# Two transformer blocks: recurrent, attention, product-key expert and feed-forward layers

A Trainium2 kernel in Tile, and a series of changes to it. Each change is traced through the code, then its result is given.

The kernel keeps the residual stream `X` in SBUF with features on partitions and tokens on the free axis. A `Stream` object loads weight blocks by DMA and splits each into a high and a low F32R part, and `mm3` sums three TensorE products per chunk into a PSUM bank. Norm statistics come from squares on ScalarE and GpSimd, column sums through TensorE and a reciprocal root in `rsq`, and `spread` turns them into rows that scale the evicted sums. `linear_g` generators are interleaved with attention and recurrence steps, and `later` and `tick` postpone work that follows an eviction. Pools give tiles their slots, and Tile's tracked dependencies order the engines; `tc.add_manual_dep` orders the function-table loads as well.

## The inputs

The reference program's inputs, by name, type and shape:

~~~text
x: float32 [1, 256, 1024]
mem: float32 [1, 256, 1024]
mix_norm_g: float32 [1, 1024]
w_in: float32 [1, 1024, 3592]
conv_w: float32 [1, 4, 1024]
conv_b: float32 [1, 1024]
igate_b: float32 [1, 4]
fgate_b: float32 [1, 4]
mlstm_norm_g: float32 [1, 512]
sb_norm_g: float32 [1, 512]
w_out: float32 [1, 1024, 1024]
xattn_norm_g: float32 [1, 1024]
mem_norm_g: float32 [1, 1024]
xattn_wq: float32 [1, 1024, 1024]
xattn_wkv: float32 [1, 1024, 2048]
xattn_wo: float32 [1, 1024, 1024]
ffn_norm_g: float32 [1, 1024]
peer_wq: float32 [1, 1024, 2048]
peer_subkeys: float32 [1, 8, 2, 128, 128]
peer_u: float32 [1, 16384, 1024]
peer_v: float32 [1, 16384, 1024]
final_norm_g: float32 [1024]
meta_tokens_2: float32 [16, 1024]
attn_norm_w_2: float32 [2, 1024]
ffn_norm_w_2: float32 [2, 1024]
mix_w_in_2: float32 [1, 1024, 3592]
conv_a_w_2: float32 [1, 3, 512]
dn_conv_w_2: float32 [1, 4, 1536]
dn_a_log_2: float32 [1, 4]
dn_dt_bias_2: float32 [1, 4]
dn_norm_w_2: float32 [1, 128]
mix_w_out_2: float32 [1, 1024, 1024]
swa_wq_2: float32 [1, 1024, 1024]
swa_wk_2: float32 [1, 1024, 256]
swa_wv_2: float32 [1, 1024, 256]
swa_q_norm_w_2: float32 [1, 64]
swa_k_norm_w_2: float32 [1, 64]
swa_sinks_2: float32 [1, 16]
swa_wo_2: float32 [1, 1024, 1024]
ffn_w_up_2: float32 [2, 1024, 5632]
ffn_conv_w_2: float32 [2, 3, 2816]
ffn_w_down_2: float32 [2, 2816, 1024]
~~~

## The kernel

This version passes the check below. Parts that the changes do not touch are left out, as marked.

~~~python
from contextlib import ExitStack
import numpy as np
import concourse.bass as bass
import concourse.tile as tile
from concourse import mybir
from concourse._compat import with_exitstack
import concourse._compat as _compat
def _quiet(msg, *args, **kwargs):
    kwargs.pop("level", None)
_compat.warn_once_per_call_stack = _quiet
_compat.log.warn_once_per_call_stack = _quiet
try:
    bass.log.warn_once_per_call_stack = _quiet
except Exception:
    pass
F32 = mybir.dt.float32
F32R = mybir.dt.float32r
F16 = mybir.dt.float16
BF16 = mybir.dt.bfloat16
U32 = mybir.dt.uint32
AF = mybir.ActivationFunctionType
OP = mybir.AluOpType
AX = mybir.AxisListType
PSUM = bass.MemoryType.PSUM
D = 1024
KC = 8
# ... lines 27 to 29 left out
NMETA = 16
EPS = 1e-6
BIG = 1.0e30
FF = 22
GB = 16
SPLIT_OUT1, SPLIT_XO, SPLIT_MIX, SPLIT_SWA = (3, 7), (3, 4, 6), (3, 4), (2, 5)
LAG, MIXR, TKR, DLR = 2, 1.05, 1.65, 4
EXPAT = "DDP"
NNOP = 0
PAT_QK, PAT_QKV = "DP", "DPP"
WB, AHEAD = 3, 1
GSCALE = 4096.0
EXPLN = "natural_log_exp_and_others"
PAR = {}
_np = 0
for _n, _c in [("mix_g", 8), ("xattn_g", 8), ("mem_g", 8), ("ffn_g", 8), ("final_g", 8),
               ("conv_w", 32), ("conv_b", 8), ("ig_b", 1), ("fg_b", 1), ("mlstm_g", 4), ("sb_g", 4),
               ("attn0_g", 8), ("attn1_g", 8), ("ffn0_g", 8), ("ffn1_g", 8), ("conva_w", 12),
# ... lines 48 to 51 left out
NPAR = _np
# ... lines 53 to 107 left out
PHASES = [("u", 0, 64), ("u", 64, 96), ("v", 0, 32), ("u", 96, 128), ("v", 32, 64), ("v", 64, 128)]
CONST1, AT1, CONSTM, ATM, CONST2, AT2 = _consts()
def _kparts(m, first, *cuts, kc=KC):
    first, cuts = min(first, m), (0, *cuts, kc)
    o = [(i, a, b) for a, b in zip(cuts, cuts[1:]) for i in range(first)]
    return o + [(i, 0, kc) for i in range(first, m)]
UP_ORDER = [0] + [x for c in range(1, FF) for x in (2 * c, 2 * c - 1)] + [2 * FF - 1]
@with_exitstack
def tile_two_blocks(ctx, tc, ws, xT, memT, metaT, par_d, wsm_d, subk_d, c1_d, cm_d, c2_d, out, dumps=None):
    nc = tc.nc
    dumps = dumps or {}
    V, G, A, PE = nc.vector, nc.gpsimd, nc.scalar, nc.tensor
    def dump(name, ap, dst=None):
        if name in dumps:
            d = dumps[name]
            nc.sync.dma_start(d if dst is None else dst(d), ap)
    cp = ctx.enter_context(tc.tile_pool(name="cp", bufs=1))
    wp = ctx.enter_context(tc.tile_pool(name="wp", bufs=1))
    xp = ctx.enter_context(tc.tile_pool(name="xp", bufs=1))
    par = cp.tile([128, NPAR], F32, name="par")
    raw0 = wp.tile([128, GB, 128], F32, name="raw", bufs=3)
    X = xp.tile([128, KC, T2], F32, name="X")
    X1 = X[:, :, NMETA:]
    early = PAR["conv_w"]
    def operands(T):
        return tuple(xp.tile([128, KC, T2], F32R, name=n, bufs=1)[:, :, :T] for n in ("xnh", "xnl"))
# ... lines 134 to 139 left out
    c1 = cp.tile([128, CONST1.shape[1]], F32, name="c1")
    wsm = cp.tile([128, KC, 16], F32, name="wsm")
    def C1(n, p=128):
        o, w = AT1[n]
        return c1[:p, o:o + w]
    def P(n, i=0, w=1, p=128):
        return par[:p, PAR[n] + i:PAR[n] + i + w]
# ... lines 147 to 150 left out
    def after(a, b):
        tc.add_manual_dep(a.ins, b.ins.name,
                          mybir.DependencyInfo(mybir.DependencyClass.NoSync, mybir.DependencyReason.DATA),
                          reason="order of the function tables")
    def act(o, i, f, **k):
        want = sets.get(f)
        if want and want != table["cur"]:
            ld = A.preload_act_table_set(want)
            for g in table["group"]:
                after(ld, g)
            table.update(cur=want, group=[], load=ld)
        r = A.activation(o, i, f, **k)
        if want:
            after(r, table["load"])
            table["group"].append(r)
        return r
    class Stream:
# ... lines 168 to 171 left out
        def tile(self):
            g, r = divmod(len(self.tiles) * 8, GB)
            if r == 0:
                if g == 0:
                    self.raw = raw0
                else:
                    self.raw = wp.tile([128, GB, 128], F32, name="raw", bufs=3)
                    self.dma = nc.sync.dma_start(self.raw, ws[g])
            s = self.raw[:, r:r + 8]
            hi = wp.tile([128, 8, 128], F32R, name="whi", bufs=WB)
            lo = wp.tile([128, 8, 128], F32R, name="wlo", bufs=WB)
            if not self.tiles:
                for z in range(0, 8, 2):
                    A.activation(hi[:, z:z + 2], s[:, z:z + 2], AF.Copy)
                    self.last = V.tensor_sub(lo[:, z:z + 2], s[:, z:z + 2], hi[:, z:z + 2].bitcast(F32))
                self.tiles.append((hi, lo))
                return
            A.activation(hi, s, AF.Copy)
            e = G if self.pat[len(self.tiles) % len(self.pat)] == "P" else V
            r = e.tensor_sub(lo, s, hi.bitcast(F32))
            if e is V:
                self.last = r
            self.tiles.append((hi, lo))
        def block(self):
            i, r = divmod(self.n, 8)
            self.n += 1
            while len(self.tiles) < min(i + 1 + AHEAD, ws.shape[0] * GB // 8):
                self.tile()
            hi, lo = self.tiles[i]
            return hi[:, r], lo[:, r]
    W = Stream()
    cur = {}
    def lbank():
        return cur["L"].tile([128, 512], F32, name="ps")
    def pbank(n=128):
        return cur["A"].tile([128, 512], F32, name="pa")[:n]
    def mm3(ps, wh, wl, xh, xl, start, stop, **k):
        PE.matmul(ps, wh, xh, start=start, stop=False, **k)
        PE.matmul(ps, wh, xl, start=False, stop=False, **k)
        PE.matmul(ps, wl, xh, start=False, stop=stop, **k)
    pend = []
    def later(n, f):
        pend.append([n, f])
    def tick(all=False):
        now = list(pend)
        pend.clear()
        for p in now:
            p[0] -= 1
            if p[0] <= 0 or all:
                p[1]()
            else:
                pend.append(p)
        if all and pend:
            tick(True)
    def linear_g(n, xa, T, evict, kc=KC, parts=None, pre=()):
        open_ps = {}
        pre, held = list(pre), []
# ... lines 229 to 247 left out
    def run(g):
        for _ in g:
            pass
    def linear(*a, **k):
        run(linear_g(*a, **k))
# ... lines 253 to 268 left out
    def chain(*g):
        for x in g:
            yield from x
    def scaled(xs, gain, T, to=None):
        hi, lo = to or operands(T)
        for k in range(KC):
            A.activation(hi[:, k], xs[:, k], AF.Identity, bias=0.0, scale=gain[:, k:k + 1])
            V.scalar_tensor_tensor(lo[:, k], xs[:, k], gain[:, k:k + 1], hi[:, k].bitcast(F32), op0=OP.mult,
                                   op1=OP.subtract)
        return hi, lo
    def rsq(x, n, pool, shape, name, bufs=1, r=None):
        r = pool.tile(shape, F32, name=name, bufs=bufs) if r is None else r
        y = pool.tile(shape, F32, name=name + "y", bufs=1)
        p = shape[0]
        act(r, x, AF.Ln, bias=C1("eps", p), scale=1.0 / n)
        act(r, r, AF.Exp, scale=-0.5)
        A.activation(y, r, AF.Square, scale=(0.5 / n) ** 0.5)
        V.scalar_tensor_tensor(y, x, n * EPS, y, op0=OP.add, op1=OP.mult)
        V.scalar_tensor_tensor(r, y, 1.5, r, op0=OP.subtract, op1=OP.mult, reverse0=True)
        return r
    def sq_sum(xs, T):
        acc = xp.tile([128, T2], F32, name="acc", bufs=1)[:, :T]
        for k in range(KC):
            sq = xp.tile([128, T2], F32, name="sq", bufs=2)[:, :T] if k else acc
            if k % 2:
                G.tensor_mul(sq, xs[:, k], xs[:, k])
            else:
                A.activation(sq, xs[:, k], AF.Square)
            if k:
                V.tensor_add(acc, acc, sq)
        return acc
    def col_sums(acc, tiles, bank, o=0, first=True):
        for i, (t0, t1) in enumerate(tiles):
            PE.matmul(bank[:t1 - t0, o + i:o + i + 1], acc[:, t0:t1], ones[:, :1], start=first and i == 0,
                      stop=True, skip_group_check=True)
    def stats(xs, T, tiles, pool, name):
        acc = sq_sum(xs, T)
        rc = pool.tile([128, len(tiles)], F32, name=name + "c")
        rb = pool.tile([128, T], F32, name=name + "b")
        def cols():
            pc = pbank()
            col_sums(acc, tiles, pc)
            rsq(fill_cols(pc, tiles, pool, name), D, pool, [128, len(tiles)], name, r=rc)
        return rc, rb, [cols, lambda: spread(rc, tiles, rb)]
    def fill_cols(pc, tiles, pool, name):
        if all(t1 - t0 == 128 for t0, t1 in tiles):
            return pc[:, :len(tiles)]
        x = pool.tile([128, len(tiles)], F32, name=name + "x")
# ... lines 317 to 321 left out
    def spread(r, tiles, rb):
        ps = pbank()
        for i, (t0, t1) in enumerate(tiles):
            n = t1 - t0
            PE.matmul(ps[:, t0:t1], r[:n, i:i + 1].to_broadcast([n, 128]), C1("ident", n)[:, :n], start=True, stop=True)
        A.activation(rb, ps[:, :rb.shape[1]], AF.Copy)
    TT1 = [(0, 128), (128, 256)]
    TT2 = [(16, 144), (144, 272), (0, 16)]
    TT3 = [(2, 130), (130, 258), (0, 2)]
    def split_to(hi, lo, x):
        A.activation(hi, x, AF.Copy)
        V.tensor_sub(lo, x, hi.bitcast(F32))
    with tc.tile_pool(name="b1", bufs=1) as bp, tc.tile_pool(name="psL", bufs=3, space=PSUM) as psL, \
            tc.tile_pool(name="psA", bufs=5, space=PSUM) as psA:
        cur.update(L=psL, A=psA)
        kT = bp.tile([128, KC, T1], F32, name="kT")
        vT = bp.tile([128, 2, D], F32, name="vM")
        with tc.tile_pool(name="mix", bufs=1) as mp:
            xa = scaled(X1, P("mix_g", 0, 8), T1)
            nc.sync.dma_start(c1, c1_d)
            _, rb, pre = stats(X1, T1, TT1, mp, "r")
            qk = mp.tile([128, KC, T1], F32, name="qk")
            so = mp.tile([128, 4, T1], F32, name="so")
            def ev_qk(m, ps):
                xpad = mp.tile([128, 3 + T1], F32, name="xpad", bufs=2)
                G.memset(xpad[:, :3], 0.0)
                V.tensor_mul(xpad[:, 3:], ps, rb)
                y = mp.tile([128, T1], F32, name="cy", bufs=2)
# ... lines 350 to 352 left out
                s = mp.tile([128, T1], F32, name="cs", bufs=2)
                act(s, y, AF.Sigmoid)
                G.tensor_mul(qk[:, m], y, s)
            def ev_o(m, ps):
                V.tensor_mul(so[:, m], ps, rb)
                act(so[:, m], so[:, m], AF.Sigmoid)
            vm = mp.tile([128, 2, 512], F32, name="vm")
            vs = mp.tile([128, 2, 512], F32, name="vs")
            def ev_v(dst, scale):
                def f(m, ps):
                    t = mp.tile([128, T1], F32, name="vt", bufs=2)
                    V.tensor_mul(t, ps, scale)
                    def flip():
                        pt = pbank()
                        for tt in range(2):
                            PE.transpose(pt[:, tt * 128:(tt + 1) * 128], t[:, tt * 128:(tt + 1) * 128], ident)
                        A.activation(dst[:, :, m * 128:(m + 1) * 128], pt[:, :T1].rearrange("p (a b) -> p a b", a=2), AF.Copy)
# ... lines 370 to 374 left out
            cm = mp.tile([128, CONSTM.shape[1]], F32, name="cm")
            memX = mp.tile([128, KC, T1], F32, name="memX")
            with tc.issue_after(W.dma.ins):
# ... lines 378 to 380 left out
                nc.sync.dma_start(X[:, :, :NMETA], metaT)
            def CM(n, p=128):
                o, w = ATM[n]
                return cm[:p, o:o + w]
            idb, mbig, mstr = (mp.tile([128, w], BF16, name=n) for n, w in (("idb", 128), ("mbig", 384), ("mstr", 384)))
            for d, s in ((idb, ident), (mbig, CM("mbig")), (mstr, CM("mstr"))):
                G.tensor_copy(d, s)
            wsh = cp.tile([128, KC, 16], F32R, name="wsh")
            wsl = cp.tile([128, KC, 16], F32R, name="wsl")
            split_to(wsh, wsl, wsm)
            W.pat = PAT_QK
            run(qk_gen)
            W.pat = "DDP"
            dump("qk", qk)
            linear(4, xa, T1, ev_o)
            dump("so", so)
            gp = lbank()
# ... lines 398 to 401 left out
            def row(name):
                return mp.tile([4, T1], F32, name=name)
# ... lines 404 to 407 left out
            qs = mp.tile([128, 4, T1], F32, name="qs")
            ks = mp.tile([128, 4, T1], F32, name="ks")
            linear(4, xa, T1, lambda m, ps: V.scalar_tensor_tensor(qs[:, m], ps, 0.125, rb, op0=OP.mult, op1=OP.mult))
            linear(4, xa, T1, lambda m, ps: V.tensor_mul(ks[:, m], ps, rb))
            xm = scaled(memX, P("mem_g", 0, 8), T1,
                        [mp.tile([128, KC, T1], F32R, name=n) for n in ("xmh", "xml")])
# ... lines 414 to 426 left out
            V.tensor_add(nm, bb, Mr)
            act(nm, nm, AF.Exp, scale=-1.0)
            ccol = mp.tile([128, 8], F32, name="ccol")
            mixh = mp.tile([128, KC, T1], F32R, name="mixh", tag="memX")
            mixl = mp.tile([128, KC, T1], F32R, name="mixl")
            def normed(c, raw, ones_m, n, gain):
                sq = mp.tile([128, T1], F32, name="hsq", bufs=3)
                G.tensor_mul(sq, raw, raw)
                def rest():
                    ps = pbank()
                    PE.matmul(ps[:, :T1], ones_m, sq, start=True, stop=True)
                    r = rsq(ps[:, :T1], n, mp, [128, T1], "hr", 2)
                    t = mp.tile([128, T1], F32, name="hx", bufs=2)
                    V.scalar_tensor_tensor(t, raw, gain, r, op0=OP.mult, op1=OP.mult)
                    split_to(mixh[:, c], mixl[:, c], t)
                later(1, rest)
            nums = so
# ... lines 444 to 451 left out
            def m_gate(h):
# ... lines 453 to 457 left out
                w = mp.tile([128, 384], F32, name="mw", bufs=2)
# ... lines 459 to 498 left out
            def s_logits(h):
                c, hh = divmod(h, 2)
                r = slice(64 * hh, 64 * hh + 64)
                pz = pbank()
                PE.matmul(pz[:, :384], idb, mstr, start=True, stop=False, skip_group_check=True)
                PE.matmul(pz[:, :T1], ks[r, c, :128], qs[r, c], start=False, stop=True, skip_group_check=True)
                PE.matmul(pz[:, T1:384], ks[r, c, 128:], qs[r, c, 128:], start=False, stop=True, skip_group_check=True)
                a = mp.tile([128, 384], F32, name="sba", bufs=2)
                A.activation(a, pz[:, :384], AF.Abs)
                act(a, a, AF.Exp, scale=-1.0)
                act(a, a, AF.Ln, bias=1.0)
                V.scalar_tensor_tensor(a, pz[:, :384], 0.0, a, op0=OP.max, op1=OP.add)
                sl[h] = pz, a
            def s_scan(h):
                pz, sp = sl[h]
                PE.matmul(pz[:, :T1], CM("negu"), sp[:, :T1], start=False, stop=True, skip_group_check=True)
                PE.matmul(pz[:, T1:384], CM("negu"), sp[:, T1:], start=False, stop=True, skip_group_check=True)
                PE.matmul(pz[:, 128:T1], CM("negones"), sp[:, T1:], start=False, stop=True, skip_group_check=True)
                w = mp.tile([128, 384], F32, name="sbw", bufs=2)
                act(w, pz[:, :384], AF.Exp)
                sl[h] = w
            def s_sum(h):
                c, hh = divmod(h, 2)
                r = slice(64 * hh, 64 * hh + 64)
                w = sl.pop(h)
                if hh == 0:
                    sl["po"] = pbank()
                po = sl["po"]
                PE.matmul(po[r, :T1], vs[:, 0, h * 64:(h + 1) * 64], w[:, :T1], start=True, stop=False,
                          skip_group_check=True)
                PE.matmul(po[r, 128:T1], vs[:, 1, h * 64:(h + 1) * 64], w[:, T1:], start=False, stop=True,
                          skip_group_check=True)
                if hh:
                    o = mp.tile([128, T1], F32, name="sbo", bufs=2)
                    A.activation(o, po[:, :T1], AF.Copy)
                    dump("sbo", o, lambda d: d[:, c])
                    normed(c, o, C1("bd64"), 64, P("sb_g", c))
            linear(4, xa, T1, ev_v(vs, rb))
            dump("vs", vs)
            mem_lin = chain(linear_g(8, xm, T1, lambda m, ps: V.tensor_mul(kT[:, m], ps, rbm)),
                            linear_g(8, xm, T1, ev_v(vT, rbm)))
            both(chain(linear_g(4, xa, T1, ev_v(vm, rb)), mem_lin), turns(slots(8, [s_logits, s_scan, s_sum]), mlstm()), MIXR)
            tick(True)
            dump("vm", vm)
            dump("kT", kT)
            dump("vM", vT)
            def add_to(xs):
                return lambda m, ps: V.tensor_add(xs[:, m], xs[:, m], ps)
            linear(8, (mixh, mixl), T1, add_to(X1), parts=_kparts(8, *SPLIT_OUT1))
            dump("x1", X1)
        with tc.tile_pool(name="xat", bufs=1) as mp:
            xa = scaled(X1, P("xattn_g", 0, 8), T1)
            rc, _, pre = stats(X1, T1, TT1, mp, "r")
            rcs = mp.tile([128, 2], F32, name="rcs")
            def scale_cols():
                pre[0]()
                V.tensor_scalar(rcs, rc, 1.0 / 16, None, op0=OP.mult)
            qT = mp.tile([128, KC, T1], F32, name="qT")
            oh = mp.tile([128, KC, T1], F32R, name="oh")
            ol = mp.tile([128, KC, T1], F32R, name="ol")
            xs = {}
            def x_soft(h):
                for tt in range(2):
# ... lines 562 to 565 left out
                    st = mp.tile([128, 4], F32, name="xst", bufs=4)
                    V.reduce_max(st[:, 0:1], pl[:, :T1], axis=AX.X)
                    V.tensor_scalar(st[:, 1:2], st[:, 0:1], rcs[:, tt:tt + 1], -1.0, op0=OP.mult, op1=OP.mult)
                    e = mp.tile([128, T1], F32, name="xe", bufs=4)
# ... lines 570 to 573 left out
            def x_flip(h):
# ... lines 575 to 579 left out
                pt = mp.tile([128, 512], F32, name="xpt", bufs=2)
# ... lines 581 to 592 left out
            def ev_xq(m, ps):
                A.activation(qT[:, m], ps, AF.Copy)
                if m % 2:
                    h = m // 2
                    if h < 3:
                        later(1, lambda: x_soft(h))
                    else:
                        x_soft(h)
                    later(2 if h < 3 else 3, lambda: x_flip(h))
                    later(3 if h < 3 else 5, lambda: x_sum(h))
            linear(8, xa, T1, ev_xq, pre=[scale_cols])
            linear(8, (oh, ol), T1, add_to(X1), parts=_kparts(8, *SPLIT_XO))
            dump("x2", X1)
    with tc.tile_pool(name="pe", bufs=1) as mp, tc.tile_pool(name="psY", bufs=1, space=PSUM) as psY, \
            tc.tile_pool(name="psG", bufs=2, space=PSUM) as psG, tc.tile_pool(name="psU", bufs=2, space=PSUM) as psU:
        cur.update(L=psU, A=psG)
        def asub():
            return mp.tile([128, 32, T1], F32, name="as", bufs=3)
        nh, nl = operands(T1)
        i1T = mp.tile([128, T1], F16, name="i1T")
        i2T = mp.tile([128, T1], F16, name="i2T")
        gT = mp.tile([128, 2, T1], F16, name="gT")
        iom = mp.tile([128, 128, 8], F16, name="iom")
        V.tensor_copy(iom, C1("iota").unsqueeze(2).to_broadcast([128, 128, 8]))
        iota = C1("iota")
        ys = [psY.tile([128, 512], F32, name=f"y{b}") for b in range(4)]
        a0 = asub().rearrange("p a b -> p (a b)")
# ... lines 620 to 634 left out
        with tc.tile_pool(name="pq", bufs=1) as tp:
            xa = scaled(X1, P("ffn_g", 0, 8), T1, [tp.tile([128, KC, T1], F32R, name=n) for n in ("xqh", "xql")])
            _, prb, pre = stats(X1, T1, TT1, tp, "pr")
            pss = {}
            def ev_pq(hp, ps):
                q = tp.tile([128, T1], F32, name="pt", bufs=3)
                V.tensor_mul(q, ps, prb)
                def score():
                    for tt in range(2):
# ... lines 644 to 647 left out
                        if hp % 4 == 3:
                            A.activation(sc[:, tt, hp - 3:hp + 1], pss[tt].rearrange("p (a b) -> p a b", a=4), AF.Copy)
                later(1, score)
                if 2 <= hp < 2 + KC:
                    k = hp - 2
                    t = tp.tile([128, T1], F32, name="pt", bufs=3)
                    V.scalar_tensor_tensor(t, X1[:, k], P("ffn_g", k), prb, op0=OP.mult, op1=OP.mult)
                    split_to(nh[:, k], nl[:, k], t)
            linear(16, xa, T1, ev_pq, pre=pre)
            tick(True)
        with tc.tile_pool(name="tk", bufs=1) as tp:
            def pace(r):
                after(r, W.last)
            def top16(vals, idx, src, n):
                s2 = tp.tile([128, 128], F32, name="s2", bufs=2)
# ... lines 663 to 667 left out
            PAIRS = [(a, 1, 16 // (a + 1)) for a in range(5)] + [(5, 3, 2), (8, 8, 1)]
            NCAND = 50
            fin = {}
            def topk(tt):
                top = tp.tile([128, 16, 16], F32, name="top")
                idx = tp.tile([128, 16, 16], U32, name="idx")
# ... lines 674 to 676 left out
                idf = tp.tile([128, 16, 16], F32, name="idf")
# ... lines 678 to 681 left out
                cv = tp.tile([128, 8, NCAND], F32, name="cv")
                ce = tp.tile([128, 8, NCAND], F32, name="ce")
# ... lines 684 to 692 left out
                best = tp.tile([128, 8, 16], F32, name="best")
                pos = tp.tile([128, 8, 16], U32, name="pos")
# ... lines 695 to 697 left out
                psf = tp.tile([128, 8, 16], F16, name="psf")
                V.tensor_copy(psf, pos)
                ex = tp.tile([128, 8, 16], F32, name="ex")
                W.pat = EXPAT
                hits = {}
                for h in range(9):
                    if h < 8:
                        eq = tp.tile([128, NCAND, 2, 8], F16, name="eq", bufs=2)
# ... lines 706 to 708 left out
                        hits[h] = tp.tile([128, 16, NCAND], F32, name="hit", bufs=2)
# ... lines 710 to 716 left out
                eu = tp.tile([128, 128], U32, name="eu")
                i1 = tp.tile([128, 128], U32, name="i1")
                f1 = tp.tile([128, 128], F32, name="f1", bufs=2)
                f2 = tp.tile([128, 128], F32, name="f2", bufs=2)
# ... lines 721 to 728 left out
                g = tp.tile([128, 8, 16], F32, name="gt", bufs=2)
                V.tensor_sub(g, best, best[:, :, 0:1].to_broadcast([128, 8, 16]))
                act(g, g, AF.Exp)
                gs = tp.tile([128, 16], F32, name="gs")
# ... lines 733 to 752 left out
        with tc.tile_pool(name="pg", bufs=1) as tp:
            R, NB = 64, 8
            def gates(r):
                for t0 in range(0, T1, NB):
                    ts = slice(t0, t0 + NB)
                    p1 = tp.tile([128, 128, NB], F16, name="p1", bufs=4)
                    V.tensor_tensor(p1, iom, i1T[:, ts].unsqueeze(1).to_broadcast([128, 128, NB]), op=OP.is_equal)
                    eq = tp.tile([128, R, NB], F16, name="eq", bufs=2)
                    V.tensor_tensor(eq, iom[:, R * r:R * r + R], i2T[:, ts].unsqueeze(1).to_broadcast([128, R, NB]),
                                    op=OP.is_equal)
                    q = tp.tile([128, 2, R, NB], F16, name="q", bufs=4)
# ... lines 764 to 774 left out
            def vphase(i0, i1):
                for i in range(i0, i1):
                    if i % 2 == 0:
                        s = subs[i // 32][:, i % 32:i % 32 + 2]
                        hh = tp.tile([128, 2, T1], F32R, name="hh", bufs=2)
                        hl = tp.tile([128, 2, T1], F32R, name="hl", bufs=2)
# ... lines 781 to 792 left out
            for m in range(KC):
                V.scalar_tensor_tensor(X1[:, m], ys[m // 2][:, (m % 2) * T1:(m % 2 + 1) * T1], 1.0 / GSCALE, X1[:, m],
                                       op0=OP.mult, op1=OP.add)
            dump("x3", X1)
    with tc.tile_pool(name="b2", bufs=1) as bp:
        banks = ExitStack()
        def split_banks(n):
            banks.close()
            cur.update(L=banks.enter_context(tc.tile_pool(name="psL2", bufs=n, space=PSUM)),
                       A=banks.enter_context(tc.tile_pool(name="psA2", bufs=8 - n, space=PSUM)))
        split_banks(3)
        c2 = bp.tile([128, CONST2.shape[1]], F32, name="c2")
        nc.sync.dma_start(c2, c2_d)
        def C2(n, p=128):
            o, w = AT2[n]
            return c2[:p, o:o + w]
# ... lines 809 to 812 left out
        def ffn(l):
            T, N, xs, tiles = (T2, T2, X, TT2) if l == 0 else (T3, T1, X[:, :, NMETA - 2:], TT3)
            with tc.tile_pool(name=f"ffn{l}", bufs=1) as mp:
                xa = scaled(xs, P(f"ffn{l}_g", 0, 8), T)
                _, rb, pre = stats(xs, T, tiles, mp, "r")
                fh = mp.tile([128, FF, N], F32R, name="fh")
                fl = mp.tile([128, FF, N], F32R, name="fl")
                sil = {}
                pad = 2 if l == 0 else 0
                def gate(c, ps):
                    xpad = mp.tile([128, pad + T], F32, name="xpad", bufs=2)
                    if pad:
                        G.memset(xpad[:, :2], 0.0)
                    V.tensor_mul(xpad[:, pad:], ps, rb)
                    y = mp.tile([128, N], F32, name="cy", bufs=2)
                    conv(y, xpad, 3, N, f"fconv{l}", 3 * c)
                    s = mp.tile([128, N], F32, name="cs", bufs=3)
                    act(s, y, AF.Silu)
                    G.tensor_mul(s, s, rb[:, T - N:])
                    sil[c] = s
                def val(c, ps):
                    y = mp.tile([128, N], F32, name="cz", bufs=2)
                    V.tensor_mul(y, ps, sil.pop(c))
                    split_to(fh[:, c], fl[:, c], y)
                vx = tuple(x[:, :, T - N:] for x in xa)
                def ev_up(i, ps):
                    c, isv = divmod(UP_ORDER[i], 2)
                    (val if isv else gate)(c, ps)
                linear(2 * FF, lambda i: vx if UP_ORDER[i] % 2 else xa, T=lambda i: N if UP_ORDER[i] % 2 else T,
                       evict=ev_up, pre=pre)
                linear(KC, (fh, fl), N, add_to(X if l == 0 else X1), kc=FF)
        with tc.tile_pool(name="m0", bufs=1) as mp:
            gg = mp.tile([128, 8], F32, name="gg")
            V.tensor_mul(gg, P("final_g", 0, 8), P("attn0_g", 0, 8))
            XM = X[:, :, :NMETA]
            xa = xh, xl = operands(T2)
            xmt = mp.tile([128, KC, NMETA], F32, name="xmt")
            V.tensor_mul(xmt, XM, P("attn0_g", 0, 8).unsqueeze(2).to_broadcast([128, KC, NMETA]))
            split_to(xh[:, :, :NMETA], xl[:, :, :NMETA], xmt)
            scaled(X1, gg, T1, (xh[:, :, NMETA:], xl[:, :, NMETA:]))
            gin = mp.tile([128, 4, T2], F32, name="gin")
            gout = mp.tile([128, 4, T2], F32, name="gout")
            sq8 = [x[:, k, :T1] for x in (gin, gout) for k in range(4)]
            for k in range(KC):
                if k % 2:
                    G.tensor_mul(sq8[k], X1[:, k], X1[:, k])
                else:
                    A.activation(sq8[k], X1[:, k], AF.Square)
            fg2 = mp.tile([128, 8, 2], F32, name="fg2")
            V.memset(fg2, 1.0)
            V.tensor_mul(fg2[:, :, 1], P("final_g", 0, 8), P("final_g", 0, 8))
            sqm = mp.tile([128, KC, NMETA], F32, name="sqm")
            accm = mp.tile([128, NMETA], F32, name="accm")
            V.tensor_mul(sqm, XM, XM)
            V.reduce_sum(accm, sqm.rearrange("p k t -> p t k"), axis=AX.X)
            rfc = mp.tile([128, 5], F32, name="rfc")
            rf, rc = rfc[:, :2], rfc[:, 2:]
            rb, rbf, rb2 = (mp.tile([128, t], F32, name=n) for n, t in (("rb", T2), ("rbf", T1), ("rb2", T2)))
            def norm_cols():
                pc = pbank()
                for k in range(KC):
                    for i, (t0, t1) in enumerate(TT1):
                        PE.matmul(pc[:, 2 * i:2 * i + 2], sq8[k][:, t0:t1], fg2[:, k], start=k == 0 and i == 0,
                                  stop=k == KC - 1, skip_group_check=True)
                col_sums(accm, [(0, NMETA)], pc, 4, False)
                x5 = mp.tile([128, 5], F32, name="x5")
                V.memset(x5, 1.0)
                V.tensor_copy(x5[:, :4].rearrange("p (a b) -> p b a", a=2), pc[:, :4].rearrange("p (b a) -> p b a", b=2))
                V.tensor_copy(x5[:NMETA, 4:5], pc[:NMETA, 4:5])
                ea = mp.tile([128, 2], F32, name="x5e")
                V.tensor_scalar(ea, x5[:, :2], EPS, D * EPS * EPS - D * EPS, op0=OP.mult, op1=OP.add)
                V.tensor_add(x5[:, 2:4], x5[:, 2:4], ea)
                rsq(x5, D, mp, [128, 5], "rfc", r=rfc)
            def norm_rows():
                spread(rc, TT2, rb)
                spread(rf, TT1, rbf)
                V.tensor_mul(rb2, rb, rb)
            zs = mp.tile([128, 4, T2], F32, name="zs")
            qkv = mp.tile([128, 12, T2], F32, name="qkv")
            pq = pbank()
            def ev_qkv(m, ps):
                xpad = mp.tile([128, 3 + T2], F32, name="xpad", bufs=2)
                G.memset(xpad[:, :3], 0.0)
                V.tensor_mul(xpad[:, 3:], ps, rb)
                y = mp.tile([128, T2], F32, name="cy", bufs=2)
                conv(y, xpad, 4, T2, "dnconv_w", 4 * m)
                act(qkv[:, m], y, AF.Silu)
                if m < 8:
                    sq = mp.tile([128, T2], F32, name="sqq", bufs=3)
# ... lines 902 to 914 left out
            for k in range(KC):
                V.scalar_tensor_tensor(X1[:, k], X1[:, k], P("final_g", k), rbf, op0=OP.mult, op1=OP.mult)
            dump("x4", X1)
            ba = mp.tile([128, 3, 8], F32, name="ba")
            V.memset(ba, 0.0)
            nx = mp.tile([128, 3, 8], F32, name="nx")
            V.memset(nx, 1.0)
            pg = pbank(8)
            for k in range(KC):
                mm3(pg[:, :T2], wsh[:, k, 8:], wsl[:, k, 8:], xa[0][:, k], xa[1][:, k], k == 0, k == KC - 1)
            gr = mp.tile([8, T2], F32, name="gr")
            A.activation(gr, pg[:, :T2], AF.Copy)
            pb = pbank()
            for i, (t0, t1) in enumerate(TT2):
                n = t1 - t0
                PE.transpose(pb[:n, 8 * i:8 * i + 8], gr[:, t0:t1], C1("ident", 8)[:, :8])
                V.tensor_scalar(ba[:n, i], pb[:n, 8 * i:8 * i + 8], rc[:n, i:i + 1], None, op0=OP.mult)
                V.tensor_copy(nx[:n, i], pq[:n, 8 * i:8 * i + 8])
            beta = mp.tile([128, 3, 4], F32, name="beta")
            act(beta, ba[:, :, :4], AF.Exp, scale=-1.0)
            V.tensor_scalar(beta, beta, 1.0, None, op0=OP.add)
            V.reciprocal(beta, beta)
            nr = rsq(nx.rearrange("p a b -> p (a b)"), 1, mp, [128, 24], "nr").rearrange("p (a b) -> p a b", b=8)
            V.tensor_scalar(nr[:, :, :4], nr[:, :, :4], 128.0 ** -0.5, None, op0=OP.mult)
            nbr = mp.tile([128, 3, 4], F32, name="nbr")
            V.scalar_tensor_tensor(nbr, nr[:, :, 4:], -1.0, beta, op0=OP.mult, op1=OP.mult)
            ga = mp.tile([128, 3, 4], F32, name="ga")
            gy = mp.tile([128, 3, 4], F32, name="gy")
            ea = mp.tile([128, 4], F32, name="ea")
            act(ea, P("a_log", 0, 4), AF.Exp)
            V.tensor_add(gy, ba[:, :, 4:], P("dt_b", 0, 4).unsqueeze(1).to_broadcast([128, 3, 4]))
            A.activation(ga, gy, AF.Abs)
            act(ga, ga, AF.Exp, scale=-1.0)
            act(ga, ga, AF.Ln, bias=1.0)
            V.scalar_tensor_tensor(ga, gy, 0.0, ga, op0=OP.max, op1=OP.add)
            V.scalar_tensor_tensor(ga, ga, -1.0, ea.unsqueeze(1).to_broadcast([128, 3, 4]), op0=OP.mult, op1=OP.mult)
            mh = mp.tile([128, KC, T2], F32R, name="mh")
            ml = mp.tile([128, KC, T2], F32R, name="ml")
            def v4(ps, n):
                return ps.rearrange("p (h t) -> p h t", h=4)[:, :, :n]
            def t4(name, n, w, bufs=2):
                return mp.tile([n, 4, w], F32, name=name, bufs=bufs)
            def k4(name, i, n, w):
                return t4(f"{name}{i}", n, w, 1)
            def over(x, n, w):
                return x.unsqueeze(1).to_broadcast([n, 4, w])
            def along(x, n, w):
                return x.unsqueeze(2).to_broadcast([n, 4, w])
            st = {}
            def prep(i):
# ... lines 965 to 972 left out
                col = mp.tile([128, 4, 4], F32, name="col", bufs=3)
# ... lines 974 to 1006 left out
                AT = k4("AT", i, n, n)
                V.tensor_mul(AT, v4(pk, n), dm)
                yield
                XT, XM = k4("XT", i, n, n), k4("XM", i, n, n)
# ... lines 1011 to 1034 left out
            def invert(i, l):
# ... lines 1036 to 1040 left out
                M = t4("lm", n, n)
# ... lines 1042 to 1045 left out
                Y = t4("Y", n, n)
# ... lines 1047 to 1059 left out
            def step(i, S, first, last):
# ... lines 1061 to 1094 left out
                ss = mp.tile([n, 4], F32, name="oss", bufs=2)
# ... lines 1096 to 1117 left out
            def ev_ah(m, ps):
                xpad = mp.tile([128, 3 + T2], F32, name="xpad", bufs=2)
                G.memset(xpad[:, :2], 0.0)
                V.tensor_mul(xpad[:, 2:2 + T2], ps, gin[:, m])
                y = mp.tile([128, T2], F32, name="cy", bufs=2)
                conv(y, xpad, 3, T2, "conva_w", 3 * m)
                V.tensor_mul(y, y, gout[:, m])
                split_to(mh[:, m], ml[:, m], y)
            both(chain(linear_g(4, xa, T2, ev_z), linear_g(4, xa, T2, lambda m, ps: V.tensor_mul(gin[:, m], ps, rb2)),
                       linear_g(4, xa, T2, lambda m, ps: V.tensor_mul(gout[:, m], ps, rb)),
                       linear_g(4, xa, T2, ev_ah)), delta(), DLR)
            tick(True)
            linear(KC, (mh, ml), T2, add_to(X), parts=_kparts(8, *SPLIT_MIX))
            dump("h1", X)
        ffn(0)
        dump("h2", X)
        split_banks(2)
        with tc.tile_pool(name="m1", bufs=1) as mp:
            xa = scaled(X, P("attn1_g", 0, 8), T2)
            rc, _, pre = stats(X, T2, TT2, mp, "r")
            rsq2 = mp.tile([128, 3], F32, name="rsq2")
            rc8 = mp.tile([128, 3], F32, name="rc8")
            rc2, rc2s, rc28 = (mp.tile([2, 1], F32, name=n) for n in ("rc2", "rc2s", "rc28"))
            def more_cols():
                V.scalar_tensor_tensor(rsq2, rc, 1.0 / 64, rc, op0=OP.mult, op1=OP.mult)
                V.tensor_scalar(rc8, rc, 0.125, None, op0=OP.mult)
                pt = pbank()
                PE.matmul(pt[:2, 0:1], C1("ident", 16)[:, 14:16], rc[:16, 2:3], start=True, stop=True)
# ... lines 1146 to 1148 left out
            kTs = mp.tile([128, 2, T2], F32, name="kTs")
            vt = mp.tile([128, 3, 256], F32, name="vt")
            qTs = mp.tile([128, KC, T3], F32, name="qTs")
            oh = mp.tile([128, KC, T3], F32R, name="oh")
            ol = mp.tile([128, KC, T3], F32R, name="ol")
            eps = C1("eps")
            def head_sq(ps, T):
                sq = mp.tile([128, T2], F32, name="sqh", bufs=3)
                A.activation(sq[:, :T], ps, AF.Square)
                return sq
            def head_cols(sq, tiles, w):
# ... lines 1160 to 1163 left out
                x = mp.tile([128, 3, 2], F32, name="hcx", bufs=2)
# ... lines 1165 to 1170 left out
            def ev_k2(m, ps):
                raw = mp.tile([128, T2], F32, name="raw2", bufs=4)
# ... lines 1173 to 1188 left out
            def ev_v2(m, ps):
                t = mp.tile([128, T2], F32, name="raw2", bufs=4)
                A.activation(t, ps, AF.Copy)
                def flip():
                    pt = pbank()
                    for i, (t0, t1) in enumerate(TT2):
                        n = t1 - t0
                        PE.transpose(pt[:n, 128 * i:128 * i + 128], t[:, t0:t1], ident)
                        V.tensor_scalar(vt[:n, i, 128 * m:128 * m + 128], pt[:n, 128 * i:128 * i + 128], rc[:n, i:i + 1],
                                        None, op0=OP.mult)
                later(1, flip)
            linear(2, xa, T2, ev_v2)
            SPAN = [(0, 144, "msk0"), (144, 272, "msk1")]
            rs, sts, pos = {}, {}, {}
            def heads(hd):
                j, hh = divmod(hd, 2)
                return j, hh, slice(64 * hh, 64 * hh + 64), j // 4
            def soft(hd):
                j, hh, rr, kc = heads(hd)
                if hh == 0:
                    sc = mp.tile([128, 2, 2], F32, name="scl", bufs=3)
                    V.tensor_mul(sc, rs[j][:, :2], rc8[:, :2].unsqueeze(2).to_broadcast([128, 2, 2]))
                    sts[j, "sc"] = sc
                sc = sts[j, "sc"]
                pl = pbank()
                lg = mp.tile([128, 416], F32, name="lg", bufs=4)
                s4 = mp.tile([128, 4, 2], F32, name="sst", bufs=4)
                sk = P("sinks", hd)
                for s, (o, w, mk) in enumerate(SPAN):
                    t0 = 2 + 128 * s
                    PE.matmul(pl[:, o:o + w], qTs[rr, j, t0:t0 + 128], kTs[rr, kc, :w], start=True, stop=True)
                    V.tensor_tensor_reduce(lg[:, o:o + w], pl[:, o:o + w], C2(mk)[:, :w], 1.0, -3.0e38, OP.add, OP.max,
                                           s4[:, 0, s:s + 1])
                V.tensor_mul(s4[:, 1], s4[:, 0], sc[:, :, hh])
                V.tensor_scalar(s4[:, 1], s4[:, 1], sk, -1.0, op0=OP.max, op1=OP.mult)
                for s, (o, w, mk) in enumerate(SPAN):
                    act(lg[:, o:o + w], lg[:, o:o + w], AF.Exp, bias=s4[:, 1, s:s + 1], scale=sc[:, s, hh:hh + 1],
                        accum_out=s4[:, 2, s:s + 1])
                act(s4[:, 3], s4[:, 1], AF.Exp, bias=sk)
                V.tensor_add(s4[:, 2], s4[:, 2], s4[:, 3])
                V.reciprocal(s4[:, 2], s4[:, 2])
                for s, (o, w, mk) in enumerate(SPAN):
                    V.tensor_scalar(lg[:, o:o + w], lg[:, o:o + w], s4[:, 2, s:s + 1], None, op0=OP.mult)
                sts[hd] = lg
            def flip(hd):
                lg = sts.pop(hd)
                pm = pbank(16)
                PE.transpose(pm[:, 0:128], lg[:, 0:16], ident)
                PE.transpose(pm[:, 128:256], lg[:, 144:160], ident)
                pb = pbank()
                PE.transpose(pb[:, 0:128], lg[:, 16:144], ident)
                PE.transpose(pb[:, 128:256], lg[:, 160:288], ident)
                PE.transpose(pb[:, 256:384], lg[:, 288:416], ident)
                pmS = mp.tile([16, T1], F32, name="pmS", bufs=3)
                pbS = mp.tile([128, 384], F32, name="pbS", bufs=3)
                A.activation(pmS, pm[:, :T1], AF.Copy)
                A.activation(pbS, pb[:, :384], AF.Copy)
                sts[hd] = pmS, pbS
            def gather(hd):
                j, hh, rr, kc = heads(hd)
                pmS, pbS = sts.pop(hd)
                if hh == 0:
                    pos[j] = pbank()
                po = pos[j]
                vc = slice(64 * (2 * kc + hh), 64 * (2 * kc + hh) + 64)
                PE.matmul(po[rr, :T1], vt[:16, 2, vc], pmS, start=True, stop=False, skip_group_check=True)
                PE.matmul(po[rr, :T1], vt[:, 0, vc], pbS[:, :256], start=False, stop=False, skip_group_check=True)
                PE.matmul(po[rr, 128:T1], vt[:, 1, vc], pbS[:, 256:], start=False, stop=True, skip_group_check=True)
                if hh:
                    split_to(oh[:, j, 2:], ol[:, j, 2:], pos.pop(j)[:, :T1])
            def early():
                pl = [pbank(2) for _ in range(2)]
                lg = mp.tile([2, 8, 2, 16], F32, name="elg")
                es = mp.tile([2, 3, 16], F32, name="ees")
# ... lines 1263 to 1267 left out
                def wide(x):
                    return x.unsqueeze(2).to_broadcast([2, 16, 16])
# ... lines 1270 to 1288 left out
                eT = mp.tile([16, 32], F32, name="eT")
# ... lines 1290 to 1308 left out
            for s in range(16 + LAG + 1):
# ... lines 1310 to 1315 left out
                if 13 <= s <= 15:
                    next(ge)
                if 0 <= s - LAG < 16:
                    flip(s - LAG)
                if s >= 16 and s - 16 < SPLIT_SWA[0]:
                    next(go)
                if s > LAG:
                    gather(s - LAG - 1)
            run(go)
            dump("h3", X)
        split_banks(3)
        ffn(1)
        banks.close()
        for k in range(0, KC, 2):
            nc.sync.dma_start(out[:, k:k + 2], X1[:, k:k + 2])
def _blocks(w, split=None):
    k, m = w.shape
    b = w.reshape(k // 128, 128, m // 128, 128).transpose(2, 0, 1, 3)
    if split:
        return np.concatenate([b[i, k0:k1] for i, k0, k1 in _kparts(m // 128, *split)], 0)
    return b.reshape(-1, 128, 128)
def _cols(v):
    return v.reshape(-1, 128).T
def _fm(x):
    return x.T.reshape(-1, 128, x.shape[0]).transpose(1, 0, 2)
_SWA_ORDER = [h for j in range(4) for h in (j, 4 + j)] + [h for j in range(4) for h in (8 + j, 12 + j)]
def layout(a):
# ... lines 1343 to 1367 left out
    def put(n, v):
        par[:v.shape[0], PAR[n]:PAR[n] + v.shape[1]] = v
    def cw(w):
        j, c = w.shape
        return w.T.reshape(c // 128, 128, j).transpose(1, 0, 2).reshape(128, -1)
# ... lines 1373 to 1385 left out
    put("a_log", np.tile(a["dn_a_log_2"][0][None], (128, 1)))
    put("dt_b", np.tile(a["dn_dt_bias_2"][0][None], (128, 1)))
    put("swaq_g", np.tile(a["swa_q_norm_w_2"][0], 2)[:, None])
    put("swak_g", np.tile(a["swa_k_norm_w_2"][0], 2)[:, None])
    put("sinks", np.tile(a["swa_sinks_2"][0][_SWA_ORDER][None], (128, 1)))
# ... lines 1391 to 1395 left out
def kernel(**inputs):
# ... lines 1397 to 1401 left out
    for n, v in arr.items():
        arrays[f"in_{n}_dram"] = v
        args[n] = nc.dram_tensor(f"in_{n}_dram", v.shape, mybir.dt.from_np(v.dtype), kind="ExternalInput").ap()
    args["out"] = nc.dram_tensor("out_0_dram", (128, KC, T1), F32, kind="ExternalOutput").ap()
# ... lines 1406 to 1411 left out
~~~

## The check

Each version is built for the chip and then run in the instruction-level simulator with its race detector on. The run must end, and the outputs must be finite and agree with the reference within bounds. A version can fail by a data race (a PSUM bank conflict among them), a semaphore race, a deadlock, NaN or inf, wrong values, a read of memory that it has not written, or a refusal by the build. The simulator fills memory that was never written with NaN and refuses most reads of bytes that still belong to an earlier tile. Tile gives a tile its slot at its first write; tiles of one tag take their slots in the order in which the code first writes them, while other ready work may be reordered; a deadlock over slots is found when the kernel is built.

## Change 1, to the kernel above

~~~diff
--- before.py
+++ after.py
@@ -286,14 +286,14 @@
         V.scalar_tensor_tensor(y, x, n * EPS, y, op0=OP.add, op1=OP.mult)
         V.scalar_tensor_tensor(r, y, 1.5, r, op0=OP.subtract, op1=OP.mult, reverse0=True)
         return r
-    def sq_sum(xs, T):
-        acc = xp.tile([128, T2], F32, name="acc", bufs=1)[:, :T]
+    def sq_sum(xs, T, scale=None, pool=xp):
+        acc = pool.tile([128, T2], F32, name="acc", bufs=1)[:, :T]
         for k in range(KC):
             sq = xp.tile([128, T2], F32, name="sq", bufs=2)[:, :T] if k else acc
-            if k % 2:
+            if scale is None and k % 2:
                 G.tensor_mul(sq, xs[:, k], xs[:, k])
             else:
-                A.activation(sq, xs[:, k], AF.Square)
+                A.activation(sq, xs[:, k], AF.Square, **({} if scale is None else {"scale": scale[:, k:k + 1]}))
             if k:
                 V.tensor_add(acc, acc, sq)
         return acc
@@ -850,14 +850,14 @@
             V.tensor_mul(xmt, XM, P("attn0_g", 0, 8).unsqueeze(2).to_broadcast([128, KC, NMETA]))
             split_to(xh[:, :, :NMETA], xl[:, :, :NMETA], xmt)
             scaled(X1, gg, T1, (xh[:, :, NMETA:], xl[:, :, NMETA:]))
-            gin = mp.tile([128, 4, T2], F32, name="gin")
-            gout = mp.tile([128, 4, T2], F32, name="gout")
-            sq8 = [x[:, k, :T1] for x in (gin, gout) for k in range(4)]
+            mh = mp.tile([128, KC, T2], F32R, name="mh")
+            ml = mp.tile([128, KC, T2], F32R, name="ml")
+            sq8 = mh[:, :, :T1].bitcast(F32)
             for k in range(KC):
                 if k % 2:
-                    G.tensor_mul(sq8[k], X1[:, k], X1[:, k])
+                    G.tensor_mul(sq8[:, k], X1[:, k], X1[:, k])
                 else:
-                    A.activation(sq8[k], X1[:, k], AF.Square)
+                    A.activation(sq8[:, k], X1[:, k], AF.Square)
             fg2 = mp.tile([128, 8, 2], F32, name="fg2")
             V.memset(fg2, 1.0)
             V.tensor_mul(fg2[:, :, 1], P("final_g", 0, 8), P("final_g", 0, 8))
@@ -872,7 +872,7 @@
                 pc = pbank()
                 for k in range(KC):
                     for i, (t0, t1) in enumerate(TT1):
-                        PE.matmul(pc[:, 2 * i:2 * i + 2], sq8[k][:, t0:t1], fg2[:, k], start=k == 0 and i == 0,
+                        PE.matmul(pc[:, 2 * i:2 * i + 2], sq8[:, k, t0:t1], fg2[:, k], start=k == 0 and i == 0,
                                   stop=k == KC - 1, skip_group_check=True)
                 col_sums(accm, [(0, NMETA)], pc, 4, False)
                 x5 = mp.tile([128, 5], F32, name="x5")
@@ -919,16 +919,13 @@
             V.memset(ba, 0.0)
             nx = mp.tile([128, 3, 8], F32, name="nx")
             V.memset(nx, 1.0)
-            pg = pbank(8)
-            for k in range(KC):
-                mm3(pg[:, :T2], wsh[:, k, 8:], wsl[:, k, 8:], xa[0][:, k], xa[1][:, k], k == 0, k == KC - 1)
-            gr = mp.tile([8, T2], F32, name="gr")
-            A.activation(gr, pg[:, :T2], AF.Copy)
-            pb = pbank()
             for i, (t0, t1) in enumerate(TT2):
                 n = t1 - t0
-                PE.transpose(pb[:n, 8 * i:8 * i + 8], gr[:, t0:t1], C1("ident", 8)[:, :8])
-                V.tensor_scalar(ba[:n, i], pb[:n, 8 * i:8 * i + 8], rc[:n, i:i + 1], None, op0=OP.mult)
+                pb = pbank()
+                for k in range(KC):
+                    mm3(pb[:n, :8], xa[0][:, k, t0:t1], xa[1][:, k, t0:t1], wsh[:, k, 8:], wsl[:, k, 8:], k == 0,
+                        k == KC - 1)
+                V.tensor_scalar(ba[:n, i], pb[:n, :8], rc[:n, i:i + 1], None, op0=OP.mult)
                 V.tensor_copy(nx[:n, i], pq[:n, 8 * i:8 * i + 8])
             beta = mp.tile([128, 3, 4], F32, name="beta")
             act(beta, ba[:, :, :4], AF.Exp, scale=-1.0)
@@ -948,6 +945,8 @@
             act(ga, ga, AF.Ln, bias=1.0)
             V.scalar_tensor_tensor(ga, gy, 0.0, ga, op0=OP.max, op1=OP.add)
             V.scalar_tensor_tensor(ga, ga, -1.0, ea.unsqueeze(1).to_broadcast([128, 3, 4]), op0=OP.mult, op1=OP.mult)
+            gin = mp.tile([128, 4, T2], F32, name="gin")
+            gout = mp.tile([128, 4, T2], F32, name="gout")
             mh = mp.tile([128, KC, T2], F32R, name="mh")
             ml = mp.tile([128, KC, T2], F32R, name="ml")
             def v4(ps, n):
~~~

The change keeps the squares for `norm_cols` in a first `mh` tile instead of `gin` and `gout`, which are allocated later, computes `ba` directly with tokens on partitions, and gives `sq_sum` two optional arguments. Two things are to be checked: whether every read of `sq8` finishes before the second `mh` takes its slot, and whether each `pb[:n, :8]` holds the full token-major sum that `ba` expects.

`sq8` is `mh[:, :, :T1].bitcast(F32)`, a view of the first tile of tag `mh` in a pool with `bufs=1`. `G` and `A` write its eight chunks, and the matmuls on `sq8[:, k, t0:t1]` in `norm_cols` read them. Those matmuls feed `pc`, `x5`, `rfc` and then `rbf`, which the printed update of `X1` uses above the second `mh = mp.tile(...)`. The readers therefore precede the second tile and need nothing from it. Its first write waits for their release and closes no circle. `gin` and `gout` are created before the `linear_g` evictions that fill them.

In `mm3(pb[:n, :8], ...)` the stationary operands are `xa[0][:, k, t0:t1]` and `xa[1][:, k, t0:t1]`, so the output has n token rows and 8 columns. Each `TT2` tile sums 8 chunks of three products, high-high, high-low and low-high, with `start` only at `k == 0`. Each `pb` is its own bank: with `pq`, four of the five `pa` slots. Row r is token t0+r, the row that `rc[:n, i:i + 1]` scales, so `ba` receives the full sums.

Verdict: it passes the check.

Result: the version passed the check.

## Change 2, on top of change 1

~~~diff
--- before.py
+++ after.py
@@ -35,7 +35,7 @@
 SPLIT_OUT1, SPLIT_XO, SPLIT_MIX, SPLIT_SWA = (3, 7), (3, 4, 6), (3, 4), (2, 5)
 LAG, MIXR, TKR, DLR = 2, 1.05, 1.65, 4
 EXPAT = "DDP"
-NNOP = 0
+NNOP = 1
 PAT_QK, PAT_QKV = "DP", "DPP"
 WB, AHEAD = 3, 1
 GSCALE = 4096.0
@@ -850,17 +850,8 @@
             V.tensor_mul(xmt, XM, P("attn0_g", 0, 8).unsqueeze(2).to_broadcast([128, KC, NMETA]))
             split_to(xh[:, :, :NMETA], xl[:, :, :NMETA], xmt)
             scaled(X1, gg, T1, (xh[:, :, NMETA:], xl[:, :, NMETA:]))
-            mh = mp.tile([128, KC, T2], F32R, name="mh")
-            ml = mp.tile([128, KC, T2], F32R, name="ml")
-            sq8 = mh[:, :, :T1].bitcast(F32)
-            for k in range(KC):
-                if k % 2:
-                    G.tensor_mul(sq8[:, k], X1[:, k], X1[:, k])
-                else:
-                    A.activation(sq8[:, k], X1[:, k], AF.Square)
-            fg2 = mp.tile([128, 8, 2], F32, name="fg2")
-            V.memset(fg2, 1.0)
-            V.tensor_mul(fg2[:, :, 1], P("final_g", 0, 8), P("final_g", 0, 8))
+            acc1 = sq_sum(X1, T1)
+            acc2 = sq_sum(X1, T1, P("final_g", 0, 8), mp)
             sqm = mp.tile([128, KC, NMETA], F32, name="sqm")
             accm = mp.tile([128, NMETA], F32, name="accm")
             V.tensor_mul(sqm, XM, XM)
@@ -870,10 +861,8 @@
             rb, rbf, rb2 = (mp.tile([128, t], F32, name=n) for n, t in (("rb", T2), ("rbf", T1), ("rb2", T2)))
             def norm_cols():
                 pc = pbank()
-                for k in range(KC):
-                    for i, (t0, t1) in enumerate(TT1):
-                        PE.matmul(pc[:, 2 * i:2 * i + 2], sq8[:, k, t0:t1], fg2[:, k], start=k == 0 and i == 0,
-                                  stop=k == KC - 1, skip_group_check=True)
+                col_sums(acc1, TT1, pc)
+                col_sums(acc2, TT1, pc, 2, False)
                 col_sums(accm, [(0, NMETA)], pc, 4, False)
                 x5 = mp.tile([128, 5], F32, name="x5")
                 V.memset(x5, 1.0)
~~~

The change replaces `sq8` and `fg2` by two `sq_sum` accumulators, `acc1` and `acc2`, whose column sums go to `pc`, and sets `NNOP` to 1. Two things are to be checked: whether the rearranged copy from `pc` to `x5` matches the column order that the two `col_sums` calls write, and whether the `first=False` matmuls into `pc` start from cleared written-bits.

`col_sums` writes column `o + i`. The call on `acc1` puts the plain sums of tokens 0–127 and 128–255 into `pc` columns 0 and 1. The call on `acc2`, with `o` equal to 2, puts the gain-weighted sums of the same two tiles into columns 2 and 3. The copy sets `x5` column 2a+b from `pc` column 2b+a, so `x5` takes `pc` columns 0, 2, 1, 3. That undid the tile-major layout `2 * i` of the version it starts from, but here it swaps the two middle columns.

The readers take columns 0–1 as plain sums: `x5[:, :2]` makes `ea`, and `rfc` is cut into `rfc[:, :2]` and `rfc[:, 2:]`. So `rf[:, 1]`, spread over tokens 128–255, comes from the weighted sum of tokens 0–127. `rc[:, 0]`, for tokens 0–127, comes from the plain sum of tokens 128–255.

The written-bits are in order: the first matmul has `start=True` on 128 partitions and clears the whole bank, so later columns overwrite. Both norms still use wrong sums, and `rbf` and `rb` carry them into `X1` and every later layer.

Verdict: it gives wrong values.

Result: the version gave wrong values.

~~~text
output 0 (1, 256, 1024): relative error 2.134e-01 (under 2e-2 is asked for); farthest at (0, 101, 378): -2.002185583114624 for -5.714808464050293
~~~

## Change 3, on top of change 1

~~~diff
--- before.py
+++ after.py
@@ -35,7 +35,7 @@
 SPLIT_OUT1, SPLIT_XO, SPLIT_MIX, SPLIT_SWA = (3, 7), (3, 4, 6), (3, 4), (2, 5)
 LAG, MIXR, TKR, DLR = 2, 1.05, 1.65, 4
 EXPAT = "DDP"
-NNOP = 0
+NNOP = 1
 PAT_QK, PAT_QKV = "DP", "DPP"
 WB, AHEAD = 3, 1
 GSCALE = 4096.0
@@ -850,17 +850,8 @@
             V.tensor_mul(xmt, XM, P("attn0_g", 0, 8).unsqueeze(2).to_broadcast([128, KC, NMETA]))
             split_to(xh[:, :, :NMETA], xl[:, :, :NMETA], xmt)
             scaled(X1, gg, T1, (xh[:, :, NMETA:], xl[:, :, NMETA:]))
-            mh = mp.tile([128, KC, T2], F32R, name="mh")
-            ml = mp.tile([128, KC, T2], F32R, name="ml")
-            sq8 = mh[:, :, :T1].bitcast(F32)
-            for k in range(KC):
-                if k % 2:
-                    G.tensor_mul(sq8[:, k], X1[:, k], X1[:, k])
-                else:
-                    A.activation(sq8[:, k], X1[:, k], AF.Square)
-            fg2 = mp.tile([128, 8, 2], F32, name="fg2")
-            V.memset(fg2, 1.0)
-            V.tensor_mul(fg2[:, :, 1], P("final_g", 0, 8), P("final_g", 0, 8))
+            acc1 = sq_sum(X1, T1)
+            acc2 = sq_sum(X1, T1, P("final_g", 0, 8), mp)
             sqm = mp.tile([128, KC, NMETA], F32, name="sqm")
             accm = mp.tile([128, NMETA], F32, name="accm")
             V.tensor_mul(sqm, XM, XM)
@@ -870,14 +861,12 @@
             rb, rbf, rb2 = (mp.tile([128, t], F32, name=n) for n, t in (("rb", T2), ("rbf", T1), ("rb2", T2)))
             def norm_cols():
                 pc = pbank()
-                for k in range(KC):
-                    for i, (t0, t1) in enumerate(TT1):
-                        PE.matmul(pc[:, 2 * i:2 * i + 2], sq8[:, k, t0:t1], fg2[:, k], start=k == 0 and i == 0,
-                                  stop=k == KC - 1, skip_group_check=True)
+                col_sums(acc1, TT1, pc)
+                col_sums(acc2, TT1, pc, 2, False)
                 col_sums(accm, [(0, NMETA)], pc, 4, False)
                 x5 = mp.tile([128, 5], F32, name="x5")
                 V.memset(x5, 1.0)
-                V.tensor_copy(x5[:, :4].rearrange("p (a b) -> p b a", a=2), pc[:, :4].rearrange("p (b a) -> p b a", b=2))
+                V.tensor_copy(x5[:, :4], pc[:, :4])
                 V.tensor_copy(x5[:NMETA, 4:5], pc[:NMETA, 4:5])
                 ea = mp.tile([128, 2], F32, name="x5e")
                 V.tensor_scalar(ea, x5[:, :2], EPS, D * EPS * EPS - D * EPS, op0=OP.mult, op1=OP.add)
~~~

The change replaces `sq8` and `fg2` by the `sq_sum` accumulators `acc1` and `acc2`, copies `pc[:, :4]` straight into `x5`, and sets `NNOP` to 1. Two things are to be checked: whether the columns that `col_sums` writes reach `x5` in the order that `ea` and `rfc` assume, and whether the `first=False` matmuls into `pc` overwrite rather than add to old data.

`sq_sum(X1, T1)` leaves the sum over `k` of the squares in `acc1`, from `xp`. The scaled call squares `P("final_g")` times `X1` on `A` and accumulates into `acc2`, from `mp`, so the two do not compete for the single `acc` slot of `xp`. `col_sums` writes column `o + i`: plain sums of the two `TT1` tiles in `pc` columns 0 and 1, weighted sums in 2 and 3. The straight copy keeps that order. `ea` reads `x5[:, :2]` and is added to `x5[:, 2:4]`; `rf` is `rfc[:, :2]`, and `rc` starts at column 2 with the tiles (16, 144) and (144, 272) of `TT2`, the same tokens counted from the start of `X`. Every sum meets its own tokens.

The first matmul of `col_sums(acc1, TT1, pc)` has `start=True` and covers 128 partitions. By the Trainium skill's page on PSUM, that clears the written-bits of the whole 2 KiB bank in all four quadrants. Columns 1 to 4 are each written once afterwards with `start=False`, and Tile keeps accesses to the bank in order. They overwrite old data, column 4 included.

Verdict: it passes the check.

Result: the version passed the check.
